# A change to a kernel

A Trainium2 kernel in raw Bass. Each change is traced through the code before it is run; then its result is given, and at the end why.

## The inputs

From the reference program:

~~~python
D_MODEL = 1024
BATCH = 1
SEQ = 1024
DEPTH = 1
MIX_WIDTH = D_MODEL
SB_HEADS = 8
SB_HEAD_DIM = 64
SB_WIDTH = SB_HEADS * SB_HEAD_DIM
SB_SCALE = SB_HEAD_DIM ** -0.5
MLA_HEADS = 4
QK_NOPE = 128
QK_ROPE = 64
V_DIM = 128
Q_LORA = 256
KV_LORA = 128
MLA_WIDTH = MLA_HEADS * V_DIM
MLA_SCALE = (QK_NOPE + QK_ROPE) ** -0.5
ROPE_BASE = 10000.0
IN_COLS = 3 * SB_WIDTH + Q_LORA + KV_LORA + QK_ROPE
D_FF = 4 * D_MODEL
BLOCK_Q = 128
NORM_EPS = 1e-6
_first_inputs = first_inputs
_narrow_inputs = first_inputs
DEPTH_2 = 2
BLOCK = 128
HEAD_DIM = 64
N_HEADS_FOX = 16
N_HEADS_DIL = 16
WIDTH_FOX = N_HEADS_FOX * HEAD_DIM
WIDTH_DIL = N_HEADS_DIL * HEAD_DIM
DIL_PATTERNS = ((128, 1), (512, 4), (2048, 16))
N_HEADS_RET = 4
RET_QK_DIM = 256
RET_V_DIM = 512
RET_CHUNK = 128
ROT_BASE = 10000.0
EPS = 1e-6
NEG = -1e30
N_EVEN = (DEPTH_2 + 1) // 2
N_ODD = DEPTH_2 // 2
EVEN_IN = 4 * WIDTH_FOX + N_HEADS_FOX + 4 * WIDTH_DIL
EVEN_MIX = WIDTH_FOX + WIDTH_DIL
f32 = jnp.float32
def setup_inputs(seed=0):
    out = dict(first_inputs(seed))
    for name, value in second_inputs(seed + 1).items():
        if name != "x":
            out[name + "_2"] = value
    return out
def setup_inputs(seed=0):
    import zlib
    import numpy as np
    out = dict(_drawn_inputs(seed))
    spreads = {}
    factors = {'even_norm_2': 8.0, 'even_b_f_2': 3.947, 'odd_norm_2': 64.0, 'final_norm_2': 7.38}
    for name, (base, spread) in spreads.items():
        noise = np.random.default_rng([zlib.crc32(name.encode()), seed]).standard_normal(out[name].shape)
        drawn = base * np.exp(spread * noise) if base else spread * noise
        out[name] = __import__('jax').numpy.asarray(drawn.astype(out[name].dtype))
    for name, factor in factors.items():
        out[name] = (out[name] * factor).astype(out[name].dtype)
    return out
~~~

## The kernel

This version passes the check below. Parts that the changes do not touch are left out, as marked.

~~~python
from contextlib import ExitStack
import numpy as np
import concourse.bass as bass
from concourse import mybir
ALU = mybir.AluOpType
ACT = mybir.ActivationFunctionType
F32 = mybir.dt.float32
FR = mybir.dt.float32r
BF16 = mybir.dt.bfloat16
I32 = mybir.dt.int32
P = 128
SEQ = 1024
D = 1024
KT = D // P
TT = SEQ // P
HALF = 512
EPS = 1e-6
NEG = -1e30
SB_HEADS, SB_DIM = 8, 64
SB_WIDTH = SB_HEADS * SB_DIM
MLA_HEADS, NOPE, ROPE, V_DIM = 4, 128, 64, 128
# ... lines 22 to 24 left out
D_FF = 4 * D
HEADS, HEAD_DIM = 16, 64
WIDTH = HEADS * HEAD_DIM
PAIRS = HEADS // 2
DIL_BASE = 4 * WIDTH + HEADS
# ... lines 30 to 38 left out
        self.sem = sem
        self.base = 0
    def at(self, v):
        return v + self.base
    def close(self, counts):
        self.base += counts
# ... lines 45 to 51 left out
    dilated = np.where(times > 0, np.log(np.maximum(times, 1)), NEG).astype(np.float32)
    half = RET_QK // 2
    inv = (1.0 / (10000.0 ** np.linspace(0.0, 1.0, half, dtype=np.float32))).astype(np.float32)
# ... lines 55 to 64 left out
def program(nc, x, positions, attn_norm_g, w_in, q_a_norm_g, w_q_b, kv_a_norm_g, w_kv_b, sb_out_norm_g,
# ... lines 66 to 68 left out
    def sem(name):
        return Mark(top.enter_context(nc.semaphore(name)))
    def allocator(ctx, stage):
        def sb(name, shape, dt=F32):
            return ctx.enter_context(nc.sbuf_tensor(f"{stage}_{name}", shape, dt))
        return sb
    sb0 = allocator(top, "all")
    ps = top.enter_context(nc.psum_tensor("ps", [P, 8, HALF], F32))
    tile_in = [sem(f"tile_in{i}") for i in range(4)]
    gain_in = sem("gain_in")
    table_in = sem("table_in")
    stored = sem("stored")
# ... lines 81 to 90 left out
    w_raw = [sem(f"w_raw{i}") for i in range(5)]
    w_go = sem("w_go")
    w_hi = sem("w_hi")
    w_lo = sem("w_lo")
    w_used = sem("w_used")
    dense_done = sem("dense_done")
    dense_out = sem("dense_out")
    added = sem("added")
    doubled = sem("doubled")
    split_hi = sem("split_hi")
    split_lo = sem("split_lo")
    gate_taken = sem("gate_taken")
    gate_exp = sem("gate_exp")
    gate_step = sem("gate_step")
    v_turned = sem("v_turned")
    v_out_act = sem("v_out_act")
    v_out_dve = sem("v_out_dve")
    scores_ready = sem("scores_ready")
    scores_taken = sem("scores_taken")
    bound_ready = sem("bound_ready")
    probs_ready = sem("probs_ready")
    probs_turned = sem("probs_turned")
    probs_out_act = sem("probs_out_act")
    probs_out_dve = sem("probs_out_dve")
    av_done = sem("av_done")
    inverse_ready = sem("inverse_ready")
    head_out = sem("head_out")
    y_turned = sem("y_turned")
    y_out = sem("y_out")
    soft_act = sem("soft_act")
    soft_dve = sem("soft_dve")
    rot_step = sem("rot_step")
    decayed = sem("decayed")
    pv_done = sem("pv_done")
    stats_done = sem("stats_done")
    relu_done = sem("relu_done")
    square_done = sem("square_done")
    h_out = [sem(f"h_out{i}") for i in range(2)]
    y_raw = [sem(f"y_raw{i}") for i in range(2)]
    step_dve = sem("step_dve")
# ... lines 131 to 136 stand in the diff
    NC = nc.dram_tensor("scratch_negc", [HEADS, SEQ], F32).ap()
    tables = {k: nc.inline_tensor(v, name=f"table_{k}") for k, v in shape_tables().items()}
    tables = {k: (v.ap() if hasattr(v, "ap") and callable(v.ap) else v) for k, v in tables.items()}
    UH = sb0("u_hi", [P, KT, SEQ], FR)
    UL = sb0("u_lo", [P, KT, SEQ], FR)
    ident = sb0("ident", [P, P])
    ident16 = sb0("ident16", [P, P], BF16)
    mask_causal = sb0("mask_causal", [P, P], BF16)
    mask_strict = sb0("mask_strict", [P, P], BF16)
# ... lines 146 to 148 left out
    one = lambda g: g.rearrange("a k n -> (a k) n")
# ... lines 150 to 152 left out
    with nc.Block() as block:
        @block.scalar
        def _(act):
            load_exp_and_ln()
        @block.sync
        def _(sp):
            sp.sem_inc(stored.sem, 16)
        @block.vector
        def _(dve):
            for m in h_out:
                dve.sem_inc(m.sem, 16)
            dve.sem_inc(head_out.sem, 1)
            dve.sem_inc(y_out.sem, 1)
        @block.gpsimd
        def _(pool):
            nc.gpsimd.memset(ident[:], 0.0).then_inc(step_pool.sem, 1)
            nc.gpsimd.memset(mask_causal[:], 0.0).then_inc(step_pool.sem, 1)
            nc.gpsimd.memset(mask_strict[:], 0.0).then_inc(step_pool.sem, 1)
            pool.wait_ge(step_pool.sem, step_pool.at(3))
            nc.gpsimd.affine_select(out=ident[:], in_=ident[:], compare_op=ALU.not_equal, fill=1.0, base=0,
                                    pattern=[[-1, P]], channel_multiplier=1).then_inc(step_pool.sem, 1)
# ... lines 174 to 177 left out
            pool.wait_ge(step_pool.sem, step_pool.at(4))
            nc.gpsimd.tensor_copy(ident16[:], ident[:]).then_inc(step_pool.sem, 1)
# ... lines 180 to 187 left out
        nc.scalar.activation(r, ln, ACT.Exp, scale=-0.5).then_inc(root.sem, 1)
# ... lines 189 to 204 left out
    def norm_stage(stage, segments, src=None, resident=None, dest=None, in_place=False, hi=None, lo=None, save=None,
                   ahead=None, opening=True):
        ctx = ExitStack()
        sb = allocator(ctx, stage)
# ... lines 209 to 217 left out
        stat = sb("stat", [P, 5, ns, TT])
# ... lines 219 to 224 left out
        block = nc.Block()
# ... lines 226 to 250 left out
            def _(pool):
                if ahead is not None:
                    w, per, unit = ahead
                    w_open_pool(pool, w)
                    for u in range(w.slots):
                        w_split(pool, w, 0, per, u, fresh=True)
# ... lines 257 to 348 left out
    class Weights:
        def __init__(self, sb, slots):
            self.slots = slots
            self.raw = sb("w_raw", [P, slots, SEQ])
            self.hi = sb("w_hi", [P, slots, SEQ], FR)
            self.lo = sb("w_lo", [P, slots, SEQ], FR)
        def slot(self, n, ap):
            return ap[:, n % self.slots, :]
    def w_load(sp, w, it, per, u, parts):
        sp.wait_ge(w_lo.sem, w_lo.at(it * per + u + 1))
        for dst, src in parts(w.raw[:, u % w.slots, :]):
            sp.dma_start(dst, src).then_inc(w_raw[u % w.slots].sem, 16)
    def w_open_pool(pool, w):
        pool.sem_inc(w_lo.sem, w.slots)
    def w_open_pe(pe, w, opening=True):
        pe.sem_inc(w_used.sem, w.slots - (1 if opening else 0))
    def w_split(pool, w, it, per, u, loads=1, fresh=False):
# ... lines 366 to 375 left out
    def w_arrived(pe, w, it, per, u):
        pe.wait_ge(w_lo.sem, w_lo.at(it * per + u + 1 + w.slots))
    def w_close(w, rounds, per, opening=True):
# ... lines 379 to 407 left out
    def product(dst, lhs, rhs, first, last, opens=False):
        (lh, ll), (rh, rl) = lhs, rhs
        ins = nc.tensor.matmul(dst, lh, rh, start=first, stop=False)
        if opens:
            ins.then_inc(w_used.sem, 1)
        nc.tensor.matmul(dst, lh, rl, start=False, stop=False)
        return nc.tensor.matmul(dst, ll, rh, start=False, stop=last)
    def w_tiles(w, u):
        s = u % w.slots
        return lambda k: (w.hi[:, s, k * P:k * P + P], w.lo[:, s, k * P:k * P + P])
    def dense_unit(w, u, dst, half, opens=False):
        tiles = w_tiles(w, u)
# ... lines 420 to 424 left out
    def cols(weight, c0):
        return lambda raw: [(raw.rearrange("p (k c) -> p k c", c=P),
                             weight.rearrange("(k p) n -> p k n", p=P)[:, :, bass.ds(c0, P)])]
# ... lines 428 to 430 left out
        rows = weight.rearrange("(k p) n -> p k n", p=P)
# ... lines 432 to 444 left out
        rows = weight.rearrange("(k p) n -> p k n", p=P)
# ... lines 446 to 453 left out
    def pair_stage(stage, kinds, rounds, weight, units, bases, w=None):
        ctx = ExitStack()
        sb = allocator(ctx, stage)
        per = len(units)
        nd = 2 * per
        gated = "g" in units
        total = rounds * len(kinds)
# ... lines 461 to 463 left out
        QN, KN, GN = sb("q_next", [P, SEQ]), sb("k_next", [P, SEQ]), sb("g_next", [P, SEQ]) if gated else None
        VN = sb("v_next", [P, SEQ])
        V = sb("v", [P, TT, P])
        Q2, K2 = sb("q_twice", [P, 2, SEQ]), sb("k_twice", [P, 2, SEQ])
        QHL, KHH, KLL = (sb(name, [P, 2, SEQ], FR) for name in ("q_hi_lo", "k_hi_hi", "k_lo_lo"))
        GT = sb("gT", [P, SEQ]) if gated else None
        GE = sb("ge", [P, SEQ]) if gated else None
        Sb = sb("scores", [P, 2, SEQ])
        Pb = sb("probs", [P, 2, SEQ])
        PT = sb("probsT", [P, SEQ])
        Y = sb("y", [P, TT, P])
        yT = sb("yT", [P, SEQ]) if gated else None
        Rb = sb("later", [P, 2, SEQ]) if "sb" in kinds else None
        bias = sb("bias", [P, 2, SEQ]) if "fox" in kinds else None
        dilated = sb("dilated", [P, SEQ]) if "dil" in kinds else None
        stat = sb("stat", [P, 4, 16])
        top_, nb, tot, inv = (stat[:, i, :] for i in range(4))
        steps = [(hh, qt) for hh in range(2) for qt in range(TT)]
        NS = len(steps)
        LONG = [s for s, (hh, qt) in enumerate(steps) if qt >= 4]
        rank = {s: n for n, s in enumerate(LONG)}
        S = [ps[:, 0:2, :].rearrange("p b c -> p (b c)"), ps[:, 2:4, :].rearrange("p b c -> p (b c)")]
        T = [ps[:, 4, :], ps[:, 5, :]]
        O = ps[:, 6, 0:SB_DIM]
# ... lines 488 to 499 left out
        block = nc.Block()
        with block:
            @block.sync
            def _(sp):
                if ahead:
                    w_load_all(sp, w, rounds, per, pair_unit(weight, bases[0]), True)
                else:
                    for start, cs in zip(starts, bases):
                        with sp.Fori(0, rounds) as it:
                            for u in range(per):
                                w_load(sp, w, it + start if start else it, per, u, cols(weight, it * P + cs[u]))
            @block.gpsimd
            def _(pool):
                w_split_all(pool, w, total, per, ahead)
# ... lines 514 to 612 left out
                    act.dma_start(dilated[:], tables["dilated"]).then_inc(gain_in.sem, 16)
                def take_half(pair, n, src):
                    u, half = halves[n]
                    at = slice(half * HALF, half * HALF + HALF)
                    act.wait_ge(dense_done.sem, dense_done.at(nd * pair + n + 1))
                    dst = dict(q=QN, k=KN, v=VN, g=GN)[units[u]]
                    nc.scalar.activation(dst[:, at], src, ACT.Copy,
                                         scale=SB_DIM ** -0.5 if units[u] == "q" else 1.0).then_inc(dense_out.sem, 1)
# ... lines 621 to 736 left out
            def _(dve):
# ... lines 738 to 755 left out
                def attend(kind, it, more):
# ... lines 757 to 791 left out
                    for s, (hh, qt) in enumerate(steps):
# ... lines 793 to 811 left out
                        else:
# ... lines 813 to 816 left out
                            nc.vector.tensor_scalar(ysl, O, inv[:, s:s + 1], None, ALU.mult)\
                                .then_inc(head_out.sem, 1)
                    if gated:
                        dve.wait_ge(stored.sem, stored.at(16 * it))
                        for g in range(2):
                            dve.wait_ge(y_turned.sem, y_turned.at(2 * it + g + 1))
                            at = slice(g * HALF, g * HALF + HALF)
                            nc.vector.tensor_tensor(yT[:, at], T[g], GT[:, at], ALU.mult).then_inc(y_out.sem, 1)
                if "dil" in kinds:
                    dve.wait_ge(gain_in.sem, gain_in.at(16))
# ... lines 827 to 835 left out
        w_close(w, total, per, opening=False)
# ... lines 837 to 849 left out
        stored.close(16 * total)
        if "sb" in kinds:
            soft_act.close(3 * NS * total)
            soft_dve.close(2 * NS * total)
        else:
            bound_ready.close(NS * total)
            inverse_ready.close(NS * total)
        if "fox" in kinds:
            table_in.close(32 * rounds)
        if "dil" in kinds:
            gain_in.close(16)
        if gated:
            gate_exp.close(4 * total)
# ... lines 863 to 868 stand in the diff
        sb = allocator(ctx, stage)
        w = Weights(sb, 5)
        c0 = 3 * SB_WIDTH
        r0 = c0 + Q_LORA + KV_LORA
        hr = ROPE // 2
        CT = sb("cT", [P, 3, SEQ])
        pos = sb("pos", [P, SEQ], I32)
        ang = sb("ang", [P, SEQ])
# ... lines 877 to 890 left out
        block = nc.Block()
        with block:
            @block.sync
            def _(sp):
                sp.dma_start(pos[:], positions.rearrange("b s -> (b s)").partition_broadcast(P))\
                    .then_inc(table_in.sem, 16)
                sp.dma_start(rf[:], tables["rope"]).then_inc(table_in.sem, 16)
                for u in range(5):
                    w_load(sp, w, 0, 5, u, units[u])
            @block.gpsimd
            def _(pool):
                w_open_pool(pool, w)
                for u in range(5):
                    w_split(pool, w, 0, 5, u, loads[u])
# ... lines 905 to 995 left out
    def mla_stage(stage, CH, CL, KR, RC, RS):
        ctx = ExitStack()
        sb = allocator(ctx, stage)
        QW = MLA_HEADS * (NOPE + ROPE)
        KW = MLA_HEADS * (NOPE + V_DIM)
        hr = ROPE // 2
        raw = sb("raw", [P, 2 * QW + KW])
        WH = sb("w_hi", [P, 2 * QW + KW], FR)
        WL = sb("w_lo", [P, 2 * QW + KW], FR)
        XH = sb("x_hi", [P, 2, 2, 2, P], FR)
        XL = sb("x_lo", [P, 2, 2, 2, P], FR)
        QN = sb("qn", [P, 2, SEQ])
        KN = sb("kn", [P, 2, SEQ])
# ... lines 1009 to 1012 left out
        Sb = sb("scores", [P, 2, SEQ])
        Pb = sb("probs", [P, 2, SEQ])
        PT = sb("probsT", [P, SEQ])
        Y = raw[:, 0:TT * 2 * V_DIM].rearrange("p (t c) -> p t c", t=TT)
        bias = sb("bias", [P, SEQ])
        stat = sb("stat", [P, 4, 16])
        top_, nb, tot, inv = (stat[:, i, :] for i in range(4))
        steps = [(hh, qt) for hh in range(2) for qt in range(TT)]
        NS = len(steps)
        LONG = [s for s, (hh, qt) in enumerate(steps) if qt >= 4]
        rank = {s: n for n, s in enumerate(LONG)}
        S = [ps[:, 0:2, :].rearrange("p b c -> p (b c)"), ps[:, 2:4, :].rearrange("p b c -> p (b c)")]
        T = [ps[:, 4, :], ps[:, 5, :]]
        O = ps[:, 6, 0:V_DIM]
# ... lines 1027 to 1037 left out
        ND = 2 * len(JOBS)
# ... lines 1039 to 1050 left out
        block = nc.Block()
# ... lines 1052 to 1245 left out
        ctx = ExitStack()
        sb = allocator(ctx, stage)
        per = ktiles // 2
# ... lines 1249 to 1255 left out
        block = nc.Block()
        with block:
            @block.sync
            def _(sp):
                w_load_all(sp, w, 2, per, out_unit(weight), ahead)
            @block.gpsimd
            def _(pool):
                w_split_all(pool, w, 2, per, ahead)
# ... lines 1264 to 1325 left out
        ctx = ExitStack()
        sb = allocator(ctx, stage)
        GT_ = 4
        rounds = D_FF // (GT_ * P)
        per = 2 * GT_
# ... lines 1331 to 1335 left out
        block = nc.Block()
        with block:
            @block.sync
            def _(sp):
                w_load_all(sp, w, rounds, per, mlp_unit(up, down), True)
            @block.gpsimd
            def _(pool):
                w_split_all(pool, w, rounds, per, True)
# ... lines 1344 to 1406 left out
        ctx = ExitStack()
        sb = allocator(ctx, stage)
# ... lines 1409 to 1412 left out
        block = nc.Block()
        with block:
            @block.sync
            def _(sp):
                sp.dma_start(b[:], b_f).then_inc(table_in.sem, 16)
                sp.wait_ge(step_dve.sem, step_dve.at(4))
                sp.dma_start(NC, C[:]).then_inc(stored.sem, 16)
                sp.wait_ge(stored.sem, stored.at(16))
            @block.tensor
            def _(pe):
                w_arrived(pe, w, 0, 1, 0)
                for half in range(2):
                    last = dense_unit(w, 0, ps[:, half, :], half)
                last.then_inc(dense_done.sem, 1)
            z = ps[0:HEADS, 0:2, :].rearrange("p b c -> p (b c)")
            @block.scalar
            def _(act):
                act.wait_ge(table_in.sem, table_in.at(16))
                act.wait_ge(dense_done.sem, dense_done.at(1))
                nc.scalar.activation(L[:], z, ACT.Abs, bias=b[:, 0:1]).then_inc(soft_act.sem, 1)
                act.wait_ge(soft_act.sem, soft_act.at(1))
                nc.scalar.activation(L[:], L[:], ACT.Exp, scale=-1.0).then_inc(soft_act.sem, 1)
                act.wait_ge(soft_act.sem, soft_act.at(2))
                nc.scalar.activation(L[:], L[:], ACT.Ln, bias=1.0).then_inc(soft_act.sem, 1)
# ... lines 1437 to 1458 left out
        ctx = ExitStack()
        sb = allocator(ctx, stage)
        per = 12
# ... lines 1462 to 1469 left out
        GT = sb("gT", [P, NV, SEQ])
        GE = sb("ge", [P, SEQ])
        yT = sb("yT", [P, NV, SEQ])
# ... lines 1473 to 1476 left out
        stat = sb("stat", [P, TT, 12])
        S = [ps[:, 0:2, :].rearrange("p b c -> p (b c)"), ps[:, 2:4, :].rearrange("p b c -> p (b c)")]
        block = nc.Block()
        with block:
            @block.sync
            def _(sp):
                sp.dma_start(COS[:], tables["ret_cos"]).then_inc(gain_in.sem, 16)
                sp.dma_start(SIN[:], tables["ret_sin"]).then_inc(gain_in.sem, 16)
                w_load_all(sp, w, RET_HEADS, per, ret_unit(weight), True)
            @block.gpsimd
            def _(pool):
                w_split_all(pool, w, RET_HEADS, per, True)
# ... lines 1489 to 1721 left out
    def weights_for(stage, slots):
        ctx = ExitStack()
        return ctx, Weights(allocator(ctx, stage), slots)
    bases = [0, SB_WIDTH, 2 * SB_WIDTH]
# ... lines 1726 to 1735 left out
    CH = sbm("c_hi", [P, 3, SEQ], FR)
    CL = sbm("c_lo", [P, 3, SEQ], FR)
    with nc.sbuf_tensor("c_rows", [P, TT, Q_LORA + KV_LORA], F32) as C:
        low_stage("low", one(w_in), C, KR, RC, RS)
        norm_stage("nc", [(0, Q_LORA, flat(q_a_norm_g)), (Q_LORA, KV_LORA, flat(kv_a_norm_g))], resident=C,
                   hi=CH, lo=CL)
    mla_stage("mla", CH, CL, KR, RC, RS)
    mla.close()
    with nc.sbuf_tensor("residual_1", [P, TT, D], F32) as X:
        held, w = weights_for("wo", 2)
        norm_stage("no", [(0, SB_WIDTH, flat(sb_out_norm_g)), (SB_WIDTH, SB_WIDTH, flat(mla_out_norm_g))], src=OM,
                   hi=UH, lo=UL, ahead=(w, KT // 2, out_unit(one(w_o))))
        out_stage("wo", KT, one(w_o), x2, X, False, w, True)
        held.close()
        held, w = weights_for("mlp", 2)
        norm_stage("nm", [(0, D, flat(mlp_norm_g))], resident=X, hi=UH, lo=UL,
                   ahead=(w, 8, mlp_unit(one(w_up), one(w_down))))
        mlp_stage("mlp", one(w_up), one(w_down), X, w)
        held.close()
        norm_stage("nf", [(0, D, final_norm_g)], resident=X, in_place=True)
        held, w = weights_for("forget", 1)
        norm_stage("ne", [(0, D, flat(even_norm))], resident=X, hi=UH, lo=UL, save=H,
# ... lines 1758 to 1765 stand in the diff
        norm_stage("nr", [(0, D, flat(odd_norm))], resident=X, hi=UH, lo=UL, save=H,
                   ahead=(w, 12, ret_unit(one(odd_w_in))))
    retention_stage("ret", one(odd_w_in), w)
    with nc.sbuf_tensor("residual_3", [P, TT, D], F32) as X:
        out_stage("wr", 2 * PAIRS, one(odd_w_out), H, X, True, w, False)
        norm_stage("nz", [(0, D, final_norm_2)], resident=X, dest=out2)
    held.close()
    top.close()
# ... lines 1774 to 1791 left out
~~~

## The check

Each version is built for the chip and then run in the instruction-level simulator with its race detector on. The run must end, and the outputs must be finite and agree with the reference within bounds. A version can fail by a data race, a semaphore race, a deadlock, NaN or inf, wrong values, a read of memory that it has not written, or a refusal by the build. The simulator fills memory that was never written with NaN and refuses most reads of bytes that still belong to an earlier tile.

## Change 1, to the kernel above

~~~diff
--- before.py
+++ after.py
@@ -131,6 +131,9 @@
     step_act = sem("step_act")
     step_pool = sem("step_pool")
     dve_go = sem("dve_go")
+    part_done = sem("part_done")
+    v_moved = sem("v_moved")
+    bias_ready = [sem(f"bias_ready{i}") for i in range(2)]
     H = nc.dram_tensor("scratch_h", [SEQ, D], F32).ap()
     OM = nc.dram_tensor("scratch_o", [SEQ, D], F32).ap()
     YT = nc.dram_tensor("scratch_yt", [2 * PAIRS, P, SEQ], F32).ap()
@@ -863,6 +866,503 @@
             gate_step.close(2 * total)
             y_turned.close(2 * total)
             y_out.close(2 * total)
+        ctx.close()
+    def even_stage(stage, kinds, rounds, weight, bases):
+        ctx = ExitStack()
+        sb = allocator(ctx, stage)
+        per = 4
+        total = rounds * len(kinds)
+        starts = [i * rounds for i in range(len(kinds))]
+        w = Weights(sb, 2)
+        QN, KN, VN, GN = (sb(name, [P, SEQ]) for name in ("q_next", "k_next", "v_next", "g_next"))
+        NEXT = (QN, KN, VN, GN)
+        QHL, KHH, KLO = (sb(name, [P, 2, SEQ], FR) for name in ("q_hi_lo", "k_hi_hi", "k_lo"))
+        GT, GE = sb("gT", [P, SEQ]), sb("ge", [P, SEQ])
+        NS = 16
+        GROUPS = 4
+        HALF_TILES = TT // 2
+        def tiles_of(g):
+            G = g % 2
+            return range(G * HALF_TILES, (G + 1) * HALF_TILES)
+        widths = [[(qt + 1) * P for qt in tiles_of(g)] for g in range(2)]
+        offs = [[sum(ws[:i]) for i in range(HALF_TILES)] for ws in widths]
+        PB = [sb(f"probs{g}", [P, sum(widths[g])]) for g in range(2)]
+        RING = 3
+        PTH, PTL = (sb(name, [P, RING, HALF], FR) for name in ("probsT_hi", "probsT_lo"))
+        VS = sb("v_hi_lo", [P, 2, TT, P], FR)
+        VS1 = sb("v_next_hi_lo", [P, TT, P], FR)
+        yT = sb("yT", [P, SEQ])
+        part = sb("y_part", [P, HALF])
+        bias = sb("bias", [P, 2, SEQ])
+        dilated = sb("dilated", [P, SEQ])
+        stat = sb("stat", [P, 4, NS])
+        top_, nb, tot, inv = (stat[:, i, :] for i in range(4))
+        S = [ps[:, 0:2, :].rearrange("p b c -> p (b c)"), ps[:, 2:4, :].rearrange("p b c -> p (b c)")]
+        T = [ps[:, 4, :], ps[:, 5, :]]
+        O = ps[:, 6, :]
+        HALF_BANK = (7, 7, 3, 7, 7, 7, 3, 7)
+        ND = 8
+        steps = [(g, j) for g in range(GROUPS) for j in range((g % 2 + 1) * HALF_TILES)]
+        NP = len(steps)
+        ends = [max(n for n, (g, j) in enumerate(steps) if g == gg) + 1 for gg in range(GROUPS)]
+        first = [0] + ends[:-1]
+        def local(n):
+            g = steps[n][0]
+            return g, n - first[g]
+        def bank_of(n):
+            return 0 if n == first[3] + 3 else n % 2
+        def columns(n):
+            g, j = steps[n]
+            return max(j - (g % 2) * HALF_TILES, 0) * P
+        def scored_at(n):
+            g, p = local(n)
+            if g % 2 == 0:
+                return {0: (0, 1), 1: (2,), 2: (3,)}.get(p, ())
+            return (p,) if p < 4 else ()
+        def scored(n):
+            g = steps[n][0]
+            return [((g + 1) % GROUPS, i) for i in scored_at(n)]
+        def eighths_at(n):
+            g, p = local(n)
+            each = 2 if g % 2 == 0 else 1
+            return range(8 * g + each * p, 8 * g + each * (p + 1))
+        def halves_ended(n):
+            return [e // 4 for e in eighths_at(n) if e % 4 == 3]
+        V_AT = {first[3] + 2: 0, first[3] + 3: 1}
+        SPLIT_ACT = {first[1] + 4: (0, 0), first[2]: (0, 1), first[2] + 1: (0, 2),
+                     first[3] + 4: (1, 0), first[3] + 5: (1, 1), first[3] + 6: (1, 2)}
+        SPLIT_DVE = {first[1] + 5: (0, 0), first[2] + 1: (0, 1), first[3] + 5: (1, 0), first[3] + 6: (1, 1)}
+        GATE_ACT = {0: (0,), 1: (1, 2), 3: (3,)}
+        GATE_DVE = {2: 0, 4: 1}
+        def main(hh):
+            return slice(hh * SB_DIM, (hh + 1) * SB_DIM)
+        block = nc.Block()
+        with block:
+            @block.sync
+            def _(sp):
+                for start, cs in zip(starts, bases):
+                    with sp.Fori(0, rounds) as it:
+                        for u in range(per):
+                            w_load(sp, w, it + start if start else it, per, u, cols(weight, it * P + cs[u]))
+            def each_pair(engine, body):
+                n = len(kinds)
+                body(kinds[0], kinds[0], 0, 2)
+                for i, (kind, start) in enumerate(zip(kinds, starts)):
+                    peeled = 1 if i + 1 < n else 2
+                    with engine.Fori(0 if i else 1, rounds - peeled) as it:
+                        body(kind, kind, it + start if start else it, 2)
+                    for left in range(peeled, 0, -1):
+                        pair = start + rounds - left
+                        nxt = kind if left > 1 else kinds[i + 1] if i + 1 < n else None
+                        body(kind, nxt, pair, min(total - 1 - pair, 2))
+            @block.gpsimd
+            def _(pool):
+                nc.gpsimd.memset(KLO[SB_DIM:P, 0, :].bitcast(F32), 0.0).then_inc(step_pool.sem, 1)
+                pool.wait_ge(step_pool.sem, step_pool.at(1))
+                nc.gpsimd.memset(KLO[0:SB_DIM, 1, :].bitcast(F32), 0.0).then_inc(step_pool.sem, 1)
+                pool.wait_ge(step_pool.sem, step_pool.at(2))
+                w_open_pool(pool, w)
+                def split(pair, u, fresh=False):
+                    s = u % w.slots
+                    pool.wait_ge(w_raw[s].sem, w_raw[s].at((pair * 2 + u // 2 + 1) * 16))
+                    if not fresh:
+                        pool.wait_ge(dense_done.sem, dense_done.at(ND * pair + 2 * u - 2))
+                    pool.sem_inc(w_go.sem, 1)
+                    nc.gpsimd.tensor_copy(w.hi[:, s, :], w.raw[:, s, :]).then_inc(w_hi.sem, 1)
+                    pool.wait_ge(w_hi.sem, w_hi.at(pair * per + u + 1))
+                    nc.gpsimd.tensor_tensor(w.lo[:, s, :], w.raw[:, s, :], w.hi[:, s, :].bitcast(F32),
+                                            ALU.subtract).then_inc(w_lo.sem, 1)
+                def normal(pair, g, i):
+                    s = HALF_TILES * g + i
+                    at = slice(offs[g % 2][i], offs[g % 2][i] + widths[g % 2][i])
+                    pool.wait_ge(inverse_ready.sem, inverse_ready.at(NS * pair + s + 1))
+                    pool.sem_inc(w_go.sem, 1)
+                    nc.gpsimd.tensor_scalar(PB[g % 2][:, at], PB[g % 2][:, at], inv[:, s:s + 1], None, ALU.mult)\
+                        .then_inc(probs_ready.sem, 1)
+                def attend(kind, nxt, it, left):
+                    for g in range(GROUPS):
+                        if g < GROUPS - 1 and left >= 1:
+                            split(it + 1, g + 1)
+                        elif g == GROUPS - 1 and left >= 2:
+                            split(it + 2, 0)
+                        if g < GROUPS - 1 or nxt:
+                            for i in range(HALF_TILES):
+                                normal(it if g < GROUPS - 1 else it + 1, (g + 1) % GROUPS, i)
+                        if g == 0:
+                            pool.wait_ge(v_out_dve.sem, v_out_dve.at(2 * it + 2))
+                            pool.wait_ge(av_done.sem, av_done.at(NP * it))
+                            pool.sem_inc(w_go.sem, 1)
+                            nc.gpsimd.tensor_copy(VS[:, 1, :, :], VS1[:].bitcast(F32)).then_inc(v_moved.sem, 1)
+                split(0, 0, True)
+                split(0, 1, True)
+                split(0, 2)
+                split(0, 3)
+                for i in range(HALF_TILES):
+                    normal(0, 0, i)
+                split(1, 0)
+                each_pair(pool, attend)
+            @block.tensor
+            def _(pe):
+                def pair_starts(pair, s):
+                    return not (isinstance(pair, int) and NS * pair + s < 2)
+                def eighth(pair, e, dst):
+                    n, piece = e // 4, e % 4
+                    u, half = n // 2, n % 2
+                    if half == 0 and piece == 0:
+                        w_arrived(pe, w, pair, per, u)
+                    tiles = w_tiles(w, u)
+                    at = slice(half * HALF, (half + 1) * HALF)
+                    for k in (2 * piece, 2 * piece + 1):
+                        last = product(dst, tiles(k), (UH[:, k, at], UL[:, k, at]), k == 0, k == KT - 1)
+                    if piece == 3:
+                        last.then_inc(dense_done.sem, 1)
+                def turn_v(pair, g, bank):
+                    if g == 0:
+                        pe.wait_ge(dense_out.sem, dense_out.at(ND * pair + 6))
+                    for c in range(4):
+                        t = 4 * g + c
+                        last = nc.tensor.transpose(T[bank][:, c * P:c * P + P], VN[:, t * P:t * P + P], ident[:])
+                    last.then_inc(v_turned.sem, 1)
+                def scores(kind, pair, g, i, more):
+                    s = HALF_TILES * g + i
+                    hh, qt = s // TT, s % TT
+                    if qt == 0:
+                        pe.wait_ge(split_hi.sem, split_hi.at(6 * pair + 3 * hh + 3))
+                        pe.wait_ge(split_lo.sem, split_lo.at(4 * pair + 2 * hh + 2))
+                    if pair_starts(pair, s):
+                        pe.wait_ge(scores_taken.sem, scores_taken.at(NS * pair + s - 1))
+                    if qt == 5 and hh == 0:
+                        pe.wait_ge(dense_out.sem, dense_out.at(ND * pair + 7))
+                    if qt == 5 and hh == 1 and more:
+                        pe.wait_ge(dense_out.sem, dense_out.at(ND * (pair + 1) + 3))
+                    at = slice(qt * P, qt * P + P)
+                    n = (qt + 1) * P
+                    for c0 in range(0, n, HALF):
+                        c1 = max(min(c0 + HALF, n), c0 + 2 * P)
+                        nc.tensor.matmul(S[s % 2][:, c0:c1], QHL[:, hh, at], KHH[:, hh, c0:c1], start=True, stop=False)
+                        last = nc.tensor.matmul(S[s % 2][:, c0:c1], QHL[:, hh, at], KLO[:, hh, c0:c1],
+                                                start=False, stop=True)
+                    if kind == "fox":
+                        last = nc.tensor.matmul(S[s % 2][:, n - P:n], ident16[:], mask_causal[:], start=False,
+                                                stop=True, skip_group_check=True)
+                    last.then_inc(scores_ready.sem, 1)
+                def turn(pair, n, more):
+                    g, j = steps[n]
+                    if n == first[g]:
+                        pe.wait_ge(probs_ready.sem, probs_ready.at(NS * pair + HALF_TILES * (g + 1)))
+                    if n == 0:
+                        pe.wait_ge(v_out_dve.sem, v_out_dve.at(2 * pair + 2))
+                    if n in (first[3] + 3, first[3] + 4):
+                        pe.wait_ge(probs_out_dve.sem, probs_out_dve.at(NP * pair + n))
+                    elif n == first[3] + 5 and more:
+                        pe.wait_ge(v_out_dve.sem, v_out_dve.at(2 * (pair + 1) + 2))
+                    elif not (isinstance(pair, int) and NP * pair + n < 2):
+                        pe.wait_ge(probs_out_dve.sem, probs_out_dve.at(NP * pair + n - 1))
+                    for i, qt in enumerate(tiles_of(g)):
+                        if qt >= j:
+                            at = offs[g % 2][i] + j * P
+                            last = nc.tensor.transpose(T[bank_of(n)][:, i * P:i * P + P], PB[g % 2][:, at:at + P],
+                                                       ident[:])
+                    last.then_inc(probs_turned.sem, 1)
+                def weigh(pair, n):
+                    g, j = steps[n]
+                    hh = g // 2
+                    pe.wait_ge(probs_out_dve.sem, probs_out_dve.at(NP * pair + n + 1))
+                    if n == first[g]:
+                        pe.wait_ge(head_out.sem, head_out.at(GROUPS * pair + g))
+                        if g == 2:
+                            pe.wait_ge(v_moved.sem, v_moved.at(pair + 1))
+                    c0 = columns(n)
+                    lhs = VS[:, hh, j, :]
+                    nc.tensor.matmul(O[:, c0:HALF], lhs, PTH[:, n % RING, c0:HALF], start=n == first[g], stop=False)
+                    nc.tensor.matmul(O[:, c0:HALF], lhs, PTL[:, n % RING, c0:HALF], start=False,
+                                     stop=n + 1 == ends[g]).then_inc(av_done.sem, 1)
+                def attend(kind, nxt, it, left):
+                    for n in range(NP):
+                        turn(it, n, nxt)
+                        if n in V_AT and nxt:
+                            g = V_AT[n]
+                            if g == 0:
+                                pe.wait_ge(probs_out_dve.sem, probs_out_dve.at(NP * it + n))
+                            else:
+                                pe.wait_ge(v_out_dve.sem, v_out_dve.at(2 * (it + 1) + 1))
+                            turn_v(it + 1, g, 1)
+                        for g, i in scored(n):
+                            if g:
+                                scores(kind, it, g, i, nxt)
+                            elif nxt:
+                                scores(nxt, it + 1, g, i, nxt)
+                        for e in eighths_at(n) if nxt else ():
+                            half = e // 4
+                            if e % 4 == 0:
+                                if HALF_BANK[half] == 7:
+                                    before = {0: 0, 1: 1, 3: 2, 4: 4, 5: 5, 7: 6}[half]
+                                    pe.wait_ge(dense_out.sem, dense_out.at(ND * (it + 1) + before))
+                                else:
+                                    pe.wait_ge(scores_taken.sem, scores_taken.at(NS * it + (8 if half == 2 else 16)))
+                            eighth(it + 1, e, ps[:, HALF_BANK[half], :])
+                        if n >= 2:
+                            weigh(it, n - 2)
+                    weigh(it, NP - 2)
+                    weigh(it, NP - 1)
+                for n in range(ND):
+                    if n >= 4:
+                        pe.wait_ge(dense_out.sem, dense_out.at(n - 3))
+                    for piece in range(4):
+                        eighth(0, 4 * n + piece, ps[:, n % 4, :])
+                turn_v(0, 0, 0)
+                turn_v(0, 1, 1)
+                pe.wait_ge(dense_out.sem, dense_out.at(ND))
+                pe.wait_ge(step_pool.sem, step_pool.at(2))
+                for i in range(HALF_TILES):
+                    scores(kinds[0], 0, 0, i, True)
+                each_pair(pe, attend)
+            @block.scalar
+            def _(act):
+                act.dma_start(dilated[:], tables["dilated"]).then_inc(gain_in.sem, 16)
+                def take_half(pair, n, bank):
+                    u, half = n // 2, n % 2
+                    act.wait_ge(dense_done.sem, dense_done.at(ND * pair + n + 1))
+                    nc.scalar.activation(NEXT[u][:, half * HALF:(half + 1) * HALF], ps[:, bank, :], ACT.Copy,
+                                         scale=SB_DIM ** -0.5 if u == 0 else 1.0).then_inc(dense_out.sem, 1)
+                def free(pair, n):
+                    if n in (0, 2):
+                        act.wait_ge(split_lo.sem, split_lo.at(4 * pair))
+                    elif n == 4:
+                        act.wait_ge(v_turned.sem, v_turned.at(2 * pair))
+                    elif n == 6:
+                        act.wait_ge(gate_step.sem, gate_step.at(2 * pair))
+                def bias_in(pair, hh):
+                    act.dma_start(bias[:, hh, :], NC[bass.ds(2 * pair + hh, 1), :].rearrange("a t -> (a t)")
+                                  .partition_broadcast(P)).then_inc(bias_ready[hh].sem, 16)
+                def split_of(pair, hh, i):
+                    src, dst = ((QN, QHL), (KN, KHH), (KN, KHH))[i]
+                    out_rows = main(1 - hh) if i == 2 else main(hh)
+                    nc.scalar.activation(dst[out_rows, hh, :], src[main(hh), :], ACT.Copy).then_inc(split_hi.sem, 1)
+                def v_hi(pair, g, bank):
+                    if g == 0 and not (isinstance(pair, int) and pair == 0):
+                        act.wait_ge(v_moved.sem, v_moved.at(pair))
+                    act.wait_ge(v_turned.sem, v_turned.at(2 * pair + g + 1))
+                    rows = T[bank].rearrange("p (t c) -> p t c", c=P)
+                    at = slice(4 * g, 4 * g + 4)
+                    nc.scalar.activation(VS[:, 0, at, 0:SB_DIM], rows[:, :, 0:SB_DIM], ACT.Copy)
+                    nc.scalar.activation(VS1[:, at, SB_DIM:P], rows[:, :, SB_DIM:P], ACT.Copy).then_inc(v_out_act.sem, 1)
+                def gate(pair, i):
+                    if i == 0:
+                        act.wait_ge(dense_out.sem, dense_out.at(ND * pair + ND))
+                        if not (isinstance(pair, int) and pair == 0):
+                            act.wait_ge(gate_step.sem, gate_step.at(2 * pair))
+                        ins = nc.scalar.activation(GE[:], GN[:], ACT.Abs)
+                    elif i == 1:
+                        act.wait_ge(gate_exp.sem, gate_exp.at(4 * pair + 1))
+                        ins = nc.scalar.activation(GE[:], GE[:], ACT.Exp, scale=-1.0)
+                    elif i == 2:
+                        act.wait_ge(gate_exp.sem, gate_exp.at(4 * pair + 2))
+                        ins = nc.scalar.activation(GE[:], GE[:], ACT.Ln, bias=1.0)
+                    else:
+                        act.wait_ge(gate_step.sem, gate_step.at(2 * pair + 1))
+                        ins = nc.scalar.activation(GE[:], GE[:], ACT.Exp)
+                    ins.then_inc(gate_exp.sem, 1)
+                def expo(pair, g, i):
+                    s = HALF_TILES * g + i
+                    at = slice(offs[g % 2][i], offs[g % 2][i] + widths[g % 2][i])
+                    z = PB[g % 2][:, at]
+                    act.wait_ge(bound_ready.sem, bound_ready.at(NS * pair + s + 1))
+                    nc.scalar.activation(z, z, ACT.Exp, bias=nb[:, s:s + 1], accum_out=tot[:, s:s + 1])\
+                        .then_inc(soft_act.sem, 1)
+                def probs_hi(pair, n):
+                    c0 = columns(n)
+                    act.wait_ge(probs_turned.sem, probs_turned.at(NP * pair + n + 1))
+                    if not (isinstance(pair, int) and NP * pair + n < RING):
+                        act.wait_ge(av_done.sem, av_done.at(NP * pair + n - RING + 1))
+                    nc.scalar.activation(PTH[:, n % RING, c0:HALF], T[bank_of(n)][:, c0:HALF], ACT.Copy)\
+                        .then_inc(probs_out_act.sem, 1)
+                def part_out(pair, g):
+                    hh = g // 2
+                    act.wait_ge(av_done.sem, av_done.at(NP * pair + ends[g]))
+                    act.wait_ge(head_out.sem, head_out.at(GROUPS * pair + g))
+                    nc.scalar.activation(part[main(hh), :], O[main(1 - hh), :], ACT.Copy).then_inc(part_done.sem, 1)
+                def attend(kind, nxt, it, left):
+                    for n in range(NP):
+                        if nxt and n >= 1:
+                            for half in halves_ended(n - 1):
+                                free(it + 1, half)
+                                take_half(it + 1, half, HALF_BANK[half])
+                        for g in range(GROUPS - 1):
+                            if n == ends[g] + 2:
+                                part_out(it, g)
+                        probs_hi(it, n)
+                        if n in V_AT and nxt:
+                            v_hi(it + 1, V_AT[n], 1)
+                        for g, i in scored(n):
+                            if g:
+                                expo(it, g, i)
+                            elif nxt:
+                                expo(it + 1, g, i)
+                        for i in GATE_ACT.get(n, ()):
+                            gate(it, i)
+                        if n in SPLIT_ACT and nxt:
+                            hh, i = SPLIT_ACT[n]
+                            if i == 0:
+                                act.wait_ge(scores_ready.sem, scores_ready.at(NS * it + TT * (hh + 1)))
+                            elif i == 1:
+                                act.wait_ge(dense_out.sem, dense_out.at(ND * (it + 1) + 4))
+                            split_of(it + 1, hh, i)
+                        if nxt == "fox" and n in (first[2], first[3] + 2):
+                            hh = 0 if n == first[2] else 1
+                            act.wait_ge(scores_taken.sem, scores_taken.at(NS * it + TT * (hh + 1)))
+                            bias_in(it + 1, hh)
+                        if n == 1 and not (isinstance(it, int) and it == 0):
+                            act.wait_ge(y_out.sem, y_out.at(GROUPS * it))
+                            act.dma_start(YT[bass.ds(it - 1, 1), :, :].rearrange("a p t -> (a p) t"),
+                                          yT[:]).then_inc(stored.sem, 16)
+                    if nxt:
+                        free(it + 1, ND - 1)
+                        take_half(it + 1, ND - 1, HALF_BANK[ND - 1])
+                    part_out(it, GROUPS - 1)
+                bias_in(0, 0)
+                bias_in(0, 1)
+                for n in range(4):
+                    take_half(0, n, n % 4)
+                for hh in range(2):
+                    for i in range(3):
+                        if hh == 0 and i == 0:
+                            act.wait_ge(dense_out.sem, dense_out.at(4))
+                        split_of(0, hh, i)
+                for n in range(4, ND):
+                    take_half(0, n, n % 4)
+                v_hi(0, 0, 0)
+                v_hi(0, 1, 1)
+                for i in range(HALF_TILES):
+                    expo(0, 0, i)
+                each_pair(act, attend)
+                act.wait_ge(y_out.sem, y_out.at(GROUPS * total))
+                act.dma_start(YT[total - 1, :, :], yT[:]).then_inc(stored.sem, 16)
+                act.wait_ge(stored.sem, stored.at(16 * total))
+            @block.vector
+            def _(dve):
+                def gate(pair, i):
+                    if i == 0:
+                        dve.wait_ge(gate_exp.sem, gate_exp.at(4 * pair + 3))
+                        nc.vector.scalar_tensor_tensor(out=GE[:], in0=GN[:], scalar=0.0, in1=GE[:], op0=ALU.min,
+                                                       op1=ALU.subtract).then_inc(gate_step.sem, 1)
+                    else:
+                        dve.wait_ge(gate_exp.sem, gate_exp.at(4 * pair + 4))
+                        nc.vector.tensor_tensor(GT[:], GN[:], GE[:], ALU.mult).then_inc(gate_step.sem, 1)
+                def split_of(pair, hh, i):
+                    m, o = main(hh), main(1 - hh)
+                    if i == 0:
+                        dve.wait_ge(split_hi.sem, split_hi.at(6 * pair + 3 * hh + 1))
+                        ins = nc.vector.tensor_tensor(QHL[o, hh, :], QN[m, :], QHL[m, hh, :].bitcast(F32),
+                                                      ALU.subtract)
+                    else:
+                        dve.wait_ge(split_hi.sem, split_hi.at(6 * pair + 3 * hh + 2))
+                        ins = nc.vector.tensor_tensor(KLO[m, hh, :], KN[m, :], KHH[m, hh, :].bitcast(F32),
+                                                      ALU.subtract)
+                    ins.then_inc(split_lo.sem, 1)
+                def v_lo(pair, g, bank):
+                    dve.wait_ge(v_out_act.sem, v_out_act.at(2 * pair + g + 1))
+                    rows = T[bank].rearrange("p (t c) -> p t c", c=P)
+                    at = slice(4 * g, 4 * g + 4)
+                    nc.vector.tensor_tensor(VS[:, 0, at, SB_DIM:P], rows[:, :, 0:SB_DIM],
+                                            VS[:, 0, at, 0:SB_DIM].bitcast(F32), ALU.subtract)
+                    nc.vector.tensor_tensor(VS1[:, at, 0:SB_DIM], rows[:, :, SB_DIM:P],
+                                            VS1[:, at, SB_DIM:P].bitcast(F32), ALU.subtract).then_inc(v_out_dve.sem, 1)
+                def bounded(kind, pair, g, i):
+                    s = HALF_TILES * g + i
+                    hh, qt = s // TT, s % TT
+                    n = (qt + 1) * P
+                    if i == 0:
+                        back = {0: -NP + ends[2], 1: -NP + ends[3], 2: ends[0], 3: ends[1]}[g]
+                        if not (isinstance(pair, int) and NP * pair + back <= 0):
+                            dve.wait_ge(probs_turned.sem, probs_turned.at(NP * pair + back))
+                    if kind == "fox" and qt == 0:
+                        dve.wait_ge(bias_ready[hh].sem, bias_ready[hh].at(16 * pair + 16))
+                    b = dilated[:, (TT - 1 - qt) * P:SEQ] if kind == "dil" else bias[:, hh, 0:n]
+                    dve.wait_ge(scores_ready.sem, scores_ready.at(NS * pair + s + 1))
+                    dve.sem_inc(dve_go.sem, 1)
+                    nc.vector.tensor_tensor_reduce(
+                        out=PB[g % 2][:, offs[g % 2][i]:offs[g % 2][i] + n], in0=S[s % 2][:, 0:n], in1=b, scale=1.0,
+                        scalar=-3e38, op0=ALU.add, op1=ALU.max, accum_out=top_[:, s:s + 1])\
+                        .then_inc(scores_taken.sem, 1)
+                    dve.wait_ge(scores_taken.sem, scores_taken.at(NS * pair + s + 1))
+                    nc.vector.tensor_scalar(nb[:, s:s + 1], top_[:, s:s + 1], -1.0, None, ALU.mult)\
+                        .then_inc(bound_ready.sem, 1)
+                def inverse(pair, g, i):
+                    s = HALF_TILES * g + i
+                    dve.wait_ge(soft_act.sem, soft_act.at(NS * pair + s + 1))
+                    nc.vector.reciprocal(inv[:, s:s + 1], tot[:, s:s + 1]).then_inc(inverse_ready.sem, 1)
+                def probs_lo(pair, n):
+                    c0 = columns(n)
+                    dve.wait_ge(probs_out_act.sem, probs_out_act.at(NP * pair + n + 1))
+                    nc.vector.tensor_tensor(PTL[:, n % RING, c0:HALF], T[bank_of(n)][:, c0:HALF],
+                                            PTH[:, n % RING, c0:HALF].bitcast(F32), ALU.subtract)\
+                        .then_inc(probs_out_dve.sem, 1)
+                def whole_out(pair, g):
+                    hh = g // 2
+                    at = slice((g % 2) * HALF, (g % 2 + 1) * HALF)
+                    if g == 0:
+                        dve.wait_ge(stored.sem, stored.at(16 * pair))
+                    dve.wait_ge(part_done.sem, part_done.at(GROUPS * pair + g + 1))
+                    nc.vector.tensor_tensor(yT[main(hh), at], O[main(hh), :], part[main(hh), :], ALU.add)\
+                        .then_inc(head_out.sem, 1)
+                    dve.wait_ge(head_out.sem, head_out.at(GROUPS * pair + g + 1))
+                    nc.vector.tensor_tensor(yT[main(hh), at], yT[main(hh), at], GT[main(hh), at], ALU.mult)\
+                        .then_inc(y_out.sem, 1)
+                def attend(kind, nxt, it, left):
+                    def steps_at(n, do):
+                        for g, i in scored(n):
+                            if g:
+                                do(kind, it, g, i)
+                            elif nxt:
+                                do(nxt, it + 1, g, i)
+                    for n in range(NP):
+                        if n >= 1:
+                            steps_at(n - 1, lambda kind, pair, g, i: inverse(pair, g, i))
+                        for g in range(GROUPS - 1):
+                            if n == ends[g] + 2:
+                                whole_out(it, g)
+                        probs_lo(it, n)
+                        if n in V_AT and nxt:
+                            v_lo(it + 1, V_AT[n], 1)
+                        steps_at(n, bounded)
+                        if n in GATE_DVE:
+                            gate(it, GATE_DVE[n])
+                        if n in SPLIT_DVE and nxt:
+                            split_of(it + 1, *SPLIT_DVE[n])
+                    whole_out(it, GROUPS - 1)
+                dve.wait_ge(gain_in.sem, gain_in.at(16))
+                for hh in range(2):
+                    for i in range(2):
+                        split_of(0, hh, i)
+                v_lo(0, 0, 0)
+                v_lo(0, 1, 1)
+                for i in range(HALF_TILES):
+                    bounded(kinds[0], 0, 0, i)
+                    inverse(0, 0, i)
+                each_pair(dve, attend)
+        w_lo.close(total * per + w.slots)
+        w_hi.close(total * per)
+        for i in range(w.slots):
+            w_raw[i].close(total * (per // w.slots) * 16)
+        dense_done.close(ND * total)
+        dense_out.close(ND * total)
+        split_hi.close(6 * total)
+        split_lo.close(4 * total)
+        for m in (v_turned, v_out_act, v_out_dve, gate_step):
+            m.close(2 * total)
+        v_moved.close(total)
+        for m in (scores_ready, scores_taken, bound_ready, soft_act, inverse_ready, probs_ready):
+            m.close(NS * total)
+        for m in (probs_turned, probs_out_act, probs_out_dve, av_done):
+            m.close(NP * total)
+        for m in (part_done, head_out, y_out, gate_exp):
+            m.close(GROUPS * total)
+        stored.close(16 * total)
+        for m in bias_ready:
+            m.close(16 * rounds)
+        gain_in.close(16)
+        step_pool.close(2)
         ctx.close()
     def low_stage(stage, weight, C, KR, RC, RS):
         ctx = ExitStack()
@@ -1758,8 +2258,8 @@
                    ahead=(w, 1, lambda it, u: cols(one(even_w_in), 4 * WIDTH)), opening=False)
         forget_stage("forget", one(even_w_in), even_b_f.rearrange("a n -> n a"), w)
         held.close()
-    pair_stage("even", ["fox", "dil"], PAIRS, one(even_w_in), "qkgv",
-               [[0, WIDTH, 3 * WIDTH, 2 * WIDTH], [DIL_BASE + i * WIDTH for i in (0, 1, 3, 2)]])
+    even_stage("even", ["fox", "dil"], PAIRS, one(even_w_in),
+               [[i * WIDTH for i in range(4)], [DIL_BASE + i * WIDTH for i in range(4)]])
     held, w = weights_for("odd", 2)
     with nc.sbuf_tensor("residual_2", [P, TT, D], F32) as X:
         out_stage("we", 2 * PAIRS, one(even_w_out), H, X, True, w, False)
~~~

### Trace

1. The diff, in order.
- Hunk 1 adds semaphores `part_done`, `v_moved` and `bias_ready[0..1]`.
- Hunk 2 adds `even_stage`: two weight slots, split operands, `PB` for two groups, a ring of three for `PTH/PTL`, `VS/VS1`, `yT`, `part`. PSUM: S in banks 0-1 and 2-3, T in 4 and 5, O in 6, projections in 7 with halves 2 and 6 in 3. It ends with the closes.
- Hunk 3 replaces the call. Column bases become q, k, v, g in `NEXT` order.

2. Bases. The old order "qkgv" had 0, W, 3W, 2W, so v was at 2W and g at 3W. The new order q, k, v, g with `i * WIDTH` gives the same columns. The dilated set agrees too.

3. Space. The new stage takes 24576 (w) + 16384 + 24576 + 8192 + 18432 (PB: 1280 and 3328 floats) + 12288 + 12288 (VS, VS1) + 4096 + 2048 + 8192 + 4096 + 256 = 135424 bytes. The visible residents take 65536 + 1280, giving 202240 against about 208 KiB. Three lines after the masks are left out, but about 10 KiB remains.

4. Step table. Groups have 4, 8, 4 and 8 steps; `ends` = 4, 12, 16, 24; `first` = 0, 4, 12, 16; NP = 24. Scores per pair number 16. Eighths: half 0 ends at n=1, then 3, 7, 11, 13, 15, 19, 23. `scored_at` gives 4 tiles in each group.

5. Weights. Unit m = 4·pair+u; `split` waits for `ND * pair + 2 * u - 2`, which is both halves of unit m-2. The raw wait `(pair*2 + u//2 + 1)*16` is the slot's own load number. Loads wait `w_lo` n+1 over an opening credit of 2, so load 2 needs split 0. Splits made: five in the prologue, four per pair while `left` is 2, three in pair 14, none in pair 15: 5 + 56 + 3 = 64. This matches 64 loads.

6. Pair loop. Body 0; Fori 1..6; pair 7 with `nxt` "dil" and left 2; Fori pairs 8..13; pair 14 with left 1; pair 15 with `nxt` None. `bias_in` runs for pairs 0..7, 128 per semaphore, equal to `16 * rounds`.

7. Can bank 3 hold a half and scores together? Half 2 starts at n=4 after `scores_taken` 16it+8, so s=7 has been read. Scores s=9 and s=11 are at most 512 wide, hence bank 2. The next use is s=13, which waits `dense_out` 8(it+1)+3. Half 6 starts after count 16, and s=5 of the next pair waits +7. Bank 7's table (0, 1, 2, 4, 5, 6) always names the previous bank-7 half, counting half 2 when it has passed; half 3 waits 2, meaning halves 0 and 1. Bank 3 is ordered.

8. Banks 4 and 5 with V. At n=18 the step uses T[0]; V goes into T[1] after count 18, so step 17 is drained. At n=19 `bank_of` gives 0 and the wait is 19, step 18 done. V's second group waits for the first group's `v_out_dve`. n=20 waits 20; n=21 returns to T[1] after `v_out_dve` +2. n=22 waits 21, step 20 done. In pair 15 n=21 waits 20, past step 17. The first step of the next pair waits step 22. Every reuse is covered.

9. O and `part`. `part_out` waits the last `av_done` of its group and the previous `head_out`; `whole_out` waits `part_done`; the next group's first `weigh` waits `head_out` 4·pair+g. Does the credit `dve.sem_inc(head_out.sem, 1)` make that wait one short? The lines after the opening block are left out. The same block credits `stored` by 16, while the forget stage waits `stored.at(16)` for one DMA of 16, which means something only if the base absorbed the credit. The printed lines thus favour absorption, and no fault is taken from an unseen line.

10. V buffers. Head 0's half is rewritten at n=18, when `av_done` is at least 16, past the head 0 steps at 12. `VS1` is rewritten after `v_moved` it+1. The pool copy waits `v_out_dve` 2it+2 and `av_done` 24it, and `weigh` at group 2 waits `v_moved`. Rows: head 0 is hi|lo and head 1 is lo|hi, so `O[main(hh)]` plus the moved other half is the full sum. Start flags: j=0 always spans all 512 columns, so later narrower steps find set bits.

11. Score operands. QHL has q_hi on main rows and q_lo on the others, KHH has k_hi on both, and KLO has k_lo on main rows with zeros elsewhere. The zeros come from two memsets that PE waits for through `step_pool` 2. The products give all but lo·lo. Next-pair splits overwrite head 0 at n=8 after `scores_ready` 16it+8 and head 1 at n=20 after 16it+16. Group 0 of the next pair waits `split_hi` +3 and `split_lo` +2, produced by n=13.

12. Is ACT's QN read at n=8 ordered after its own write at n=4? No direct `dense_out` wait stands there. Yet `probs_hi(8)` waits `av_done` 6; `weigh(5)` waits for `probs_lo(5)`, which waits for `probs_hi(5)`, issued after that write. The Trainium skill's PSUM page states that the ScalarE queue is strict FIFO, so the later completion covers it. DVE's `GT` read in `whole_out` follows its own `head_out` wait, later than the gate product, and is covered likewise.

13. PB and stats. Waits `back` = -8, 0, 4, 12 name the group that last used each buffer: group 2 and group 3 of the previous pair, then groups 0 and 1. `probs_turned` implies `probs_ready`, so `inv` may be rewritten. Ring: slot n%3 waits `weigh(n-3)`, issued at PE iteration n-1, and 24 divides by 3.

14. Deadlock. PE at n=2 needs half 0 taken at ACT's n=2, which needs only n=1 work. PE at n=6 holds `weigh(4)` for `whole_out` at DVE n=6, which needs `weigh(3)` from n=5. PE at n=12 needs half 3 taken at ACT n=12, half ended at 11. Pool at g=2 waits half 3 and then normalises for n=16. Group 3 ends with `part_out` after the last half; the next `weigh(0)` comes at n=2. No cycle appears.

15. Operand rules. GpSimd touches SBUF only. DVE's pairs of SBUF inputs start in the same quadrant: `QN[m]` with `QHL[m]`, `yT[main]` with `GT[main]`. Matmuls stay within one bank, including the 512..768 widening.

16. Gate and stores. GE gives the log-sigmoid, exp, then GN·GE. `stored` 16·pair guards yT, and the store waits `y_out` 4it. Closes equal per-pair counts: 8, 6, 4, 2, 16, 24, 4 and 1. `w_go` and `dve_go` have no printed waits.

17. The riskiest new access is the reuse of `O` and `part`, closed by `head_out.at(GROUPS * pair + g)`, followed by V in bank 5, closed by the waits at n=18..21. Remaining doubt lies in left-out bases and strict builder rules. The forecast is a pass.

Verdict before the run: it passes the check (chance of passing: 77 in 100).

### Result

The version passed the check. It also gave the right result on a Trainium2 chip.

## Why change 1 passed

A near version failed with a data race:

~~~text
RaceCondition: Serialization hazard (Pool instruction with Q7 core 0 writing SBUF partitions 64-79 then Pool instruction with Q7 core 4 writing SBUF partitions 64-79): the earlier instruction is Pool instruction #218 and engine Pool is only synchronized with Pool instructions through #217 when the current instruction issues; two Q7 cores both reading, or both writing, the same 16 SBUF partitions at the same time can corrupt data and hang the Pool engine (seen on trn2 hardware). Make the Pool engine wait for the earlier instruction's completion before it issues the current one.
Earlier instruction:
[cut]
~~~

From that version to this one:

~~~diff
--- before.py
+++ after.py
@@ -958,6 +958,8 @@
             @block.gpsimd
             def _(pool):
-                nc.gpsimd.memset(KLO[SB_DIM:P, 0, :].bitcast(F32), 0.0)
+                nc.gpsimd.memset(KLO[SB_DIM:P, 0, :].bitcast(F32), 0.0).then_inc(step_pool.sem, 1)
+                pool.wait_ge(step_pool.sem, step_pool.at(1))
                 nc.gpsimd.memset(KLO[0:SB_DIM, 1, :].bitcast(F32), 0.0).then_inc(step_pool.sem, 1)
+                pool.wait_ge(step_pool.sem, step_pool.at(2))
                 w_open_pool(pool, w)
                 def split(pair, u, fresh=False):
@@ -1112,5 +1114,5 @@
                 turn_v(0, 1, 1)
                 pe.wait_ge(dense_out.sem, dense_out.at(ND))
-                pe.wait_ge(step_pool.sem, step_pool.at(1))
+                pe.wait_ge(step_pool.sem, step_pool.at(2))
                 for i in range(HALF_TILES):
                     scores(kinds[0], 0, 0, i, True)
@@ -1361,5 +1363,5 @@
             m.close(16 * rounds)
         gain_in.close(16)
-        step_pool.close(1)
+        step_pool.close(2)
         ctx.close()
     def low_stage(stage, weight, C, KR, RC, RS):
~~~

The place that could most easily break is the opening of `even_stage` on Pool. `memset(KLO[SB_DIM:P, 0, :]...)` starts at partition 64, so Q7 core 0 writes partitions 64-79. The first `split(0, 0, True)` then issues `tensor_copy(w.hi[:, s, :], ...)` over all 128 partitions from start 0, where core 4 writes 64-79. The bytes differ but the partitions are shared. The message supplies the rule: two Q7 cores both writing the same 16 partitions at once can corrupt data and hang the engine. The Trainium skill's GPSIMD page adds that consecutive Pool instructions are no barrier between cores.

In the near version the first memset carried no increment and Pool waited for neither memset; only PE waited, and `w_raw` orders a DMA. The reported pair is likely that first memset and that copy: the second memset covers only partitions 0-63.

Here both memsets increment `step_pool`, and Pool runs `pool.wait_ge(step_pool.sem, step_pool.at(1))` and then `.at(2)` before any split. Every later Pool compute instruction in the stage starts at partition 0 over all 128 partitions, so each core keeps its own 16. PE's wait for 2 and `step_pool.close(2)` match the two increments.

The trace in hindsight. The forecast was right, but no step closed the risk that the near version exposes. Step 11 cites the memsets only as "two memsets that PE waits for through `step_pool` 2", which covers the matmul's read of the zeros; Pool's own waits are never examined. Step 15 says "GpSimd touches SBUF only" and does not ask about start partitions.

The recounts hold: 135424 bytes, 64 splits, 24 steps, 128 per bias semaphore.

Step 9 rested on left-out lines about the `head_out` credit, and step 3 on three left-out lines that it could not see. The pass settles both for the build and the simulator. The chip run gave the right result. Step 17 names `O` and `part` as riskiest; no run shown tests that choice.

To carry over. When a change adds a Pool instruction that starts at a partition other than 0, check that Pool itself has a wait for its completion or an explicit drain before a Pool instruction with another start partition touches the same 16 partitions in the same way (both reading, or both writing), even at different bytes; a wait on PE alone does not order Pool.
